# A change to a kernel

A Trainium2 kernel in Tile. Each change is traced through the code before it is run; then its result is given, and at the end why.

## The inputs

From the reference program:

~~~python
D_MODEL = 1024
BATCH = 1
SEQ = 512
DEPTH = 1
CHUNK = 64
N_MEM = 256
EPS = 1e-6
ROPE_THETA = 10000.0
NEG = -1e30
A_HEADS = 4
A_DK = 64
A_DV = 2 * A_DK
A_QK_W = A_HEADS * 2 * A_DK
A_WIDTH = A_HEADS * A_DV
Q_BLOCK = 128
B_HEADS = 8
B_DH = 64
B_WIDTH = B_HEADS * B_DH
B_LEFT_CHUNKS = 8
B_MAX_REL = 256
X_HEADS = 4
X_DH = D_MODEL // X_HEADS
D_FF = -(-(8 * D_MODEL) // (3 * 256)) * 256
OFF_QA = 0
OFF_KA = OFF_QA + A_QK_W
OFF_VA = OFF_KA + A_QK_W
OFF_QB = OFF_VA + A_WIDTH
OFF_KB = OFF_QB + B_WIDTH
OFF_VB = OFF_KB + B_WIDTH
OFF_GA = OFF_VB + B_WIDTH
OFF_GB = OFF_GA + D_MODEL
IN_COLS = OFF_GB + D_MODEL
DEPTH_2 = 2
QBLOCK = 64
N_EVEN = (DEPTH_2 + 1) // 2
N_ODD = DEPTH_2 // 2
A_HEADS_2 = 8
A_HEAD_DIM = 64
A_WIDTH_2 = A_HEADS_2 * A_HEAD_DIM
IDX_HEADS = 16
IDX_DIM = 64
TOPK_MAX = 256
REL_BUCKETS = 32
REL_MAX_DIST = 128
B_GROUPS = 8
B_GROUP_DIM = 64
B_WIDTH_2 = B_GROUPS * B_GROUP_DIM
B_CHUNK = 128
C_HEADS = 8
C_KEY_DIM = 128
C_VAL_DIM = 128
D_FF_2 = 2816
def setup_inputs(seed=0):
    out = dict(first_inputs(seed))
    for name, value in second_inputs(seed + 1).items():
        if name != "x":
            out[name + "_2"] = value
    return out
def setup_inputs(seed=0):
    import zlib
    import numpy as np
    out = dict(_drawn_inputs(seed))
    spreads = {}
    factors = {'rel_bias': 5.01,
     'norm_cross_g': 4.871,
     'norm_mem_g': 3.845,
     'ab_idx_k_norm_2': 196.992,
     'ab_b_s_2': 57.557,
     'ffn_conv_b_2': 21.002,
     'norm_ffn_g': 4.368,
     'rel_bias_2': 11.158,
     'hgrn_lb_2': 6.696,
     'ab_gmlp_norm_2': 24.859,
     'c_out_norm_2': 17.11,
     'ffn_norm_2': 8.0}
    for name, (base, spread) in spreads.items():
        noise = np.random.default_rng([zlib.crc32(name.encode()), seed]).standard_normal(out[name].shape)
        drawn = base * np.exp(spread * noise) if base else spread * noise
        out[name] = __import__('jax').numpy.asarray(drawn.astype(out[name].dtype))
    for name, factor in factors.items():
        out[name] = (out[name] * factor).astype(out[name].dtype)
    return out
~~~

## The kernel

This version passes the check below. Parts that the changes do not touch are left out, as marked.

~~~python
import math
from contextlib import ExitStack, contextmanager
import numpy as np
import concourse.bass as bass
import concourse.tile as tile
from concourse import mybir
F32 = mybir.dt.float32
F32R = mybir.dt.float32r
BF = mybir.dt.bfloat16
U8 = mybir.dt.uint8
AF = mybir.ActivationFunctionType
ALU = mybir.AluOpType
AX = mybir.AxisListType
P = 128
T = 512
D = 1024
KT = 8
NM = 256
FF = 2816
FT = 22
EPS = 1e-6
NEG = -1e30
CUT = 64
UNITS = {"x": 9, "o": 16, "c": 5, "t": 4, "g": 21, "h": 8, "a": 9, "y": 10}
WBUFS = 2
ZBUFS = 3
RBUFS = 3
RATE = {"a": 7, "b": 5, "x": 3.5, "i": 1, "s": 1.6, "d": 2, "h": 4.5}
HEAD_EVERY = 5
LEAD0 = 16, 8
LEAD = 6, 10
WARM = 11
MTAG = ["g"] * 18 + ["y"] * 10 + ["h"] * 8 + ["a"] * 8
GB = "hhhhgggg"
QK_B = (1, 0), (0, 0), (1, 1), (1, 2), (0, 1), (0, 2), (1, 3), (0, 3)
UPTO = 99
DUMPS = {}
VEC_COLS = {}
def vec_layout():
    cols, at = {}, 0
    for name, n in (
        ("norm_mix_g", 8), ("norm_cross_g", 8), ("norm_mem_g", 8), ("norm_ffn_g", 8),
        ("norm_final_g", 8), ("mix0", 8), ("mix1", 8), ("ffn0", 8), ("ffn1", 8),
        ("final2", 8), ("lb0", 8), ("lb1", 8), ("subln", 1), ("c_out", 1), ("ikn", 1), ("gmlp", 4),
        ("cw00", 44), ("cw01", 44), ("cw02", 44), ("cb0", 44),
        ("cw10", 44), ("cw11", 44), ("cw12", 44), ("cb1", 44),
    ):
        cols[name] = at
        at += n
    return cols, at
VC, NV = vec_layout()
def groups(n, head):
    return [(0, head)] + [(a, 1) for a in range(head, n)]
class Kern:
    def __init__(self, tc, ctx, d):
        self.tc, self.nc, self.d = tc, tc.nc, d
        self.ahead, self.slow = [], True
        self.line, self.owed = [], 0
        ctxp = lambda **k: ctx.enter_context(tc.tile_pool(**k))
        self.cp = ctxp(name="const", bufs=1)
        self.wp = ctxp(name="wts", bufs=2)
        self.up = ctxp(name="unit", bufs=1)
        self.sp = ctxp(name="small", bufs=16)
        self.bp = ctxp(name="bias", bufs=4)
        self.pg = ctxp(name="pg", bufs=4, space=bass.MemoryType.PSUM)
        self.ps = ctxp(name="ps", bufs=2, space=bass.MemoryType.PSUM)
        self.pt = ctxp(name="pt", bufs=1, space=bass.MemoryType.PSUM)
        self.po = ctxp(name="po", bufs=1, space=bass.MemoryType.PSUM)
        self.dp = ctxp(name="scratch", bufs=1, space=bass.MemoryType.DRAM)
    def u(self, name, tag, dt=F32):
        return self.up.tile([P, T], dt, name=name, tag="u" + tag, bufs=UNITS[tag])
    def small(self, name, n=4, parts=P):
        return self.sp.tile([parts, n], F32, name=name, tag=f"s{n}")
    def col(self, name, k=0):
        c = VC[name] + k
        return self.vecs[:, c:c + 1]
    def load(self, src):
        raw = self.wp.tile([P, 1024], F32, name="wraw", tag="wraw", bufs=RBUFS)
        w = src.shape[1]
        self.wdma = self.nc.sync.dma_start(raw[:, :w], src).ins
        return raw
    def stream(self, src, eng=None):
        nc = self.nc
        eng = eng or nc.vector
        w = src.shape[2]
        for c in range(src.shape[0]):
            raw = self.ahead.pop(0) if self.ahead else self.load(src[c])
            hi = self.wp.tile([P, 1024], F32R, name="whi", tag="whi", bufs=WBUFS)
            lo = self.wp.tile([P, 1024], F32R, name="wlo", tag="wlo", bufs=WBUFS)
            with self.tc.high_priority():
                step = w // 2 if self.slow else w
                for a in range(0, w, step):
                    p = slice(a, a + step)
                    nc.scalar.copy(hi[:, p], raw[:, p])
                    eng.tensor_tensor(lo[:, p], raw[:, p], hi[:, p], op=ALU.subtract)
                self.slow = False
            yield hi, lo
    def blocks(self, src, eng):
        for hi, lo in self.stream(src, eng):
            for b in range(0, 1024, P):
                yield hi[:, b:b + P], lo[:, b:b + P]
    def mm3(self, out, w, x, start, stop):
        mm = self.nc.tensor.matmul
        mm(out, w[0], x[0], start=start, stop=False)
        mm(out, w[0], x[1], start=False, stop=False)
        return mm(out, w[1], x[0], start=False, stop=stop).ins
    def fm(self, src, xs, evac, first=0, head=1, eng=None):
        kt = len(xs)
        blk = self.blocks(src, eng)
        for n0, g in groups(src.shape[0] * 8 // kt, head):
            pss = []
            for k in range(kt):
                for n in range(g):
                    while xs[k] is None:
                        yield False
                    w = xs[k][0].shape[1]
                    if k == 0:
                        pss.append(self.pg.tile([P, T], F32, name="pg", tag="pg"))
                    self.mm = self.mm3(pss[n][:, :w], next(blk), xs[k], k == 0, k == kt - 1)
                    if k == kt - 1:
                        evac(first + n0 + n, pss[n])
                    yield True
    def tm512(self, src, xs, evac, eng=None):
        nt = xs[0][0].shape[1] // P
        pss = [None] * nt
        for c, (hi, lo) in enumerate(self.stream(src, eng)):
            for j in range(nt):
                if c == 0:
                    pss[j] = self.pg.tile([P, T], F32, name="pg", tag="pg")
                ts = slice(j * P, j * P + P)
                for k in range(2):
                    xh, xl = xs[2 * c + k]
                    s = slice(k * 512, k * 512 + 512)
                    self.mm = self.mm3(pss[j], (xh[:, ts], xl[:, ts]), (hi[:, s], lo[:, s]),
                                       c == 0 and k == 0, c == 3 and k == 1)
                    if c == 3 and k == 1:
                        evac(j, pss[j])
                    yield True
    def run(self, *gens):
        for g in gens:
            for ok in g:
                assert ok
    def lead(self, gen, n):
        for _ in range(n):
            assert next(gen)
        return self.tc.issue_after(self.mm)
    def fill(self, n):
        self.owed = min(self.owed + n, 40)
        while self.owed >= 1 and self.line:
            ok = next(self.line[0], None)
            if ok is None:
                self.line.pop(0)
            elif ok:
                self.owed -= 1
            else:
                return
        if not self.line:
            self.owed = 0
    def finish(self, gen=None):
        while self.line and (gen is None or gen in self.line):
            g = self.line.pop(0)
            self.run(g)
            if g is gen:
                return
    def split(self, src, name, scale=None, n=T, tag="o", tag2=None):
        nc = self.nc
        h = self.u(name + "h", tag, F32R)
        l = self.u(name + "l", tag2 or tag, F32R)
        if scale is None:
            nc.scalar.copy(h[:, :n], src)
            nc.vector.tensor_tensor(l[:, :n], src, h[:, :n], op=ALU.subtract)
        else:
            nc.scalar.activation(h[:, :n], src, AF.Copy if isinstance(scale, float) else AF.Identity, scale=scale)
            nc.vector.scalar_tensor_tensor(l[:, :n], src, scale, h[:, :n].bitcast(F32),
                                           op0=ALU.mult, op1=ALU.subtract)
        return h[:, :n], l[:, :n]
# ... lines 177 to 190 left out
    def token_mean(self, acc, n=T, div=D, parts=P, eps=EPS):
        nc = self.nc
        nt = n // P
        ps = self.pt.tile([P, T], F32, name="pst", tag="pt")
        for j in range(nt):
            nc.tensor.matmul(ps[:, j:j + 1], acc[:parts, j * P:j * P + P], self.ones[:parts, 0:1],
                             start=True, stop=True)
        ms = self.small("ms")
        nc.vector.tensor_scalar(ms[:, :nt], ps[:, :nt], 1.0 / div, eps, op0=ALU.mult, op1=ALU.add)
        return ms
    def norm(self, gen, acc):
        with self.lead(gen, LEAD[0]):
            rs = self.rsqrt(self.token_mean(acc))
        dg = self.diag(rs)
        with self.lead(gen, LEAD[1]):
            return rs, self.bcast(rs, dg=dg)
    def rsqrt(self, ms, n=4):
        rs = self.small("rs", ms.shape[1])
        self.rs = self.nc.gpsimd.tensor_tensor(rs[:, :n], ms[:, :n], self.mhalf[:, :n], op=ALU.pow).ins
        return rs
    def diag(self, rs, n=T):
        nc, nt = self.nc, n // P
        out, rest = [], rs
        with self.tc.high_priority():
            for i in range(2):
                r = self.sp.tile([P, 4], F32R, name="rsr", tag="r4")
# ... lines 217 to 226 left out
    def bcast(self, rs, n=T, dg=None):
        nc = self.nc
        ps = self.pt.tile([P, T], F32, name="psb", tag="pt")
        for i, t in enumerate(dg or self.diag(rs, n)):
            nc.tensor.matmul(ps[:, :n], self.onesr, t[:, :n], start=i == 0, stop=i == 1)
        out = self.u("rsb", "c")
        nc.scalar.copy(out[:, :n], ps[:, :n])
        return out
    def along(self, rs, n):
        ps = self.pt.tile([P, T], F32, name="psb", tag="pt")
        for j in range(n // P):
            self.nc.tensor.matmul(ps[:, j * P:j * P + P], rs[:, j:j + 1].to_broadcast([P, P]), self.ident,
                                  start=True, stop=True)
        return ps
    def consts(self):
        nc, d = self.nc, self.d
        self.vecs = self.cp.tile([P, NV + 1], F32, name="vecs")
        self.ident = self.cp.tile([P, P], F32, name="ident")
        self.identb = self.cp.tile([P, P], BF, name="identb")
        self.ones = self.cp.tile([P, P], F32, name="ones")
        self.onesr = self.cp.tile([P, P], F32R, name="onesr")
        self.mhalf = self.cp.tile([P, 32], F32, name="mhalf")
        self.corner = self.cp.tile([P, CUT], BF, name="corner")
        self.zq, self.zn = [[self.cp.tile([P, P], F32R, name=f"zq{a}{n}") for n in range(ZBUFS)] for a in range(2)], 0
# ... lines 251 to 254 left out
        ps = self.ps.tile([P, T], F32, name="warm", tag="ps")
        for _ in range(WARM):
# ... lines 257 to 262 left out
    def more_consts(self):
        nc, d = self.nc, self.d
        nc.sync.dma_start(self.ident, d["ident"])
        nc.sync.dma_start(self.vecs[:, 8:NV], d["vecs"][:, 8:])
        nc.vector.tensor_copy(self.identb, self.ident)
    def toeplitz(self, ext):
        dr = self.dp.tile([8, 32, 768], F32, name="ext_dram")
        for c, e in enumerate(ext):
            self.nc.gpsimd.dma_start(dr[:, :, c * 384:c * 384 + 384], e[:, None, :].to_broadcast([8, 32, 384]))
        def load(h, mask):
            bt = self.bp.tile([P, 512], F32, name="bt", tag="bt")
            for a in range(4):
                src = bass.AP(tensor=dr.tensor, offset=dr.offset + h * 32 * 768 + 255 - 32 * a,
                              ap=[[767, 32], [1, 512]])
                with self.tc.issue_after(self.rs):
                    self.nc.gpsimd.dma_start(bt[32 * a:32 * a + 32], src)
            if mask:
                self.nc.gpsimd.memset(bt[:CUT, 512 - CUT:], NEG)
            return bt
        return load
    def bias_attention(self, qT, kT, v, load, masks, out, rate, packed=False):
        nc = self.nc
        st = {}
        def step(p, i):
            W = P * (i + 1)
# ... lines 288 to 292 left out
            for a in range(2):
                h, r = 2 * p + a, slice(64 * a, 64 * a + 64)
                ps = self.ps.tile([P, T], F32, name="psc", tag="ps")
# ... lines 296 to 314 left out
            for a in range(2):
                pt = self.pt.tile([P, T], F32, name="ptr", tag="pt")
# ... lines 317 to 323 left out
            if i == 0:
                st[p, "po"] = self.po.tile([P, T], F32, name="po", tag="po")
# ... lines 326 to 333 left out
        self.pipeline([step(p, i) for p in range(4) for i in range(4)], rate, 2)
    def pipeline(self, steps, rate, every=1):
        live, steps, r = [], list(steps), 0
        while live or steps:
            with self.tc.issue_after(self.mm), self.tc.high_priority():
                live = [g for g in live if next(g, self) is not self]
                if steps and r % every == 0:
                    s = steps.pop(0)
                    if next(s, self) is not self:
                        live.append(s)
            r += 1
            self.fill(rate)
# ... lines 346 to 358 left out
    def pack_k(self, z, tag):
        lo, out = self.u("kl", tag, F32R), []
        for a in (0, 64):
            t = self.u("khh", tag, F32R)
            for b in (0, 64):
                self.nc.scalar.copy(t[b:b + 64], z[a:a + 64])
            self.nc.vector.tensor_tensor(lo[a:a + 64], z[a:a + 64], t[a:a + 64], op=ALU.subtract)
            out.append((t, lo))
        return out
    def pad_q(self, q, a, i):
        z = self.zq[a // 64][self.zn % (2 * ZBUFS) // 2]
        self.zn += 1
        self.nc.gpsimd.tensor_copy(z[a:a + 64], q[a:a + 64, i * P:i * P + P])
        return z
    def score(self, ps, q, k, w, i, W, last=True):
        q = q[:, i * P:i * P + P]
        self.nc.tensor.matmul(ps[:, :W], q, k[0][:, :W], start=True, stop=False)
        self.nc.tensor.matmul(ps[:, :W], q if w is None else w, k[1][:, :W], start=False, stop=last)
    def to_feature(self, o, name, scale=None, tag="y"):
        nc = self.nc
        pt = self.pt.tile([P, T], F32, name="ptf", tag="pt")
        for f in range(4):
            nc.tensor.transpose(pt[:, f * P:f * P + P], o[:, f * P:f * P + P], self.ident)
        return self.split(pt, name, scale, tag=tag)
    def gelu2(self, u, t):
        nc = self.nc
        nc.scalar.activation(t, u, AF.Square, scale=math.sqrt(0.044715))
        nc.vector.scalar_tensor_tensor(t, t, 1.0, u, op0=ALU.add, op1=ALU.mult)
        nc.scalar.activation(t, t, AF.Tanh, scale=math.sqrt(2.0 / math.pi))
        nc.vector.scalar_tensor_tensor(t, t, 1.0, u, op0=ALU.add, op1=ALU.mult)
    def dump(self, name, tiles):
        if name in DUMPS:
            for k, t in enumerate(tiles):
                self.nc.sync.dma_start(self.d["dump_" + name][k], t)
    def mix(self):
# ... lines 394 to 397 left out
        raw = self.wp.tile([P, 1024], F32, name="wraw", tag="wraw", bufs=RBUFS)
# ... lines 399 to 413 left out
        def rope(dst, pack):
            def evac(n, ps):
                r, sw = self.u("rope", "y"), self.u("sw", "t")
                with self.tc.high_priority():
                    for b in range(0, P, 32):
                        nc.scalar.copy(sw[b:b + 32], ps[b ^ 32:(b ^ 32) + 32])
                    nc.vector.tensor_tensor(r, ps, cos, op=ALU.mult)
                    nc.vector.tensor_tensor(sw, sw, sin, op=ALU.mult)
                    nc.vector.tensor_tensor(r, r, sw, op=ALU.add)
                    dst[2 * n:2 * n + 2] = pack(r)
            return evac
        def tok(dst, nm):
            def evac(j, ps):
                t = self.u(nm, "g")
                nc.scalar.activation(t, ps, AF.Identity, scale=rst[:, j:j + 1])
                dst[j] = t
            return evac
        va = [None] * 4
        first = self.tm512(w[8:12], op, tok(va, "va"))
# ... lines 433 to 443 left out
        lv = self.u("lv", "a")[:, :256]
        nc.sync.dma_start(lv, bass.AP(tensor=d["lam"].tensor, offset=d["lam"].offset, ap=[[0, P], [1, 256]]))
        lp = self.u("lp", "a")
        ls = self.cp.tile([P, 4], F32, name="ls")
# ... lines 448 to 456 left out
        g8 = self.cp.tile([P, 1], F32, name="g8")
# ... lines 458 to 468 left out
        def step(h, i):
            W = P * (i + 1)
# ... lines 471 to 478 left out
            for c in range(2):
                ps = self.ps.tile([P, T], F32, name="psa", tag="ps")
# ... lines 481 to 494 left out
            pt = self.pt.tile([P, T], F32, name="pta", tag="pt")
# ... lines 496 to 500 left out
            if i == 0:
                st[h, "po"] = self.po.tile([P, T], F32, name="poa", tag="po")
# ... lines 503 to 514 left out
        qb, kb, vb = [None] * 8, [None] * 8, [None] * 4
        def heads(n, ps):
            key, p = QK_B[n]
            z = self.u("zb", "t")
            nc.vector.tensor_tensor(z, ps, rsb if key else rs8, op=ALU.mult)
            if key:
                kb[2 * p:2 * p + 2] = self.pack_k(z, "g")
            else:
                qb[2 * p:2 * p + 2] = self.pack_q(z, "yy" if p == 0 else "hh")
        tg = {}
        def gate(which, tag):
            def evac(n, ps):
                z = self.u("zg", tag[n])
                nc.vector.tensor_tensor(z, ps, rsb, op=ALU.mult)
                nc.scalar.activation(z, z, AF.Tanh, scale=0.5)
                tg[which, n] = z
            return evac
        mo = [None] * KT
        def merge(which):
            def evac(n, ps):
                m = tg[which, n]
                nc.vector.scalar_tensor_tensor(m, m, 1.0, ps, op0=ALU.add, op1=ALU.mult)
                if which == "b":
                    (nc.vector if n > 2 else nc.gpsimd).tensor_tensor(m, m, tg["a", n], op=ALU.add)
                    mo[n] = self.split(m, "mo", 0.5)
            return evac
        ybh = [None] * 4
        qk = self.fm(w[16:24], op, heads)
        self.line = pairs[3:6] + [self.tm512(w[12:16], op, tok(vb, "vb"))] + pairs[6:] + [
            qk, self.fm(w[24:32], op, gate("a", "g" * 8))]
        self.pipeline([step(h, i) for h in range(4) for i in range(4)], RATE["a"])
# ... lines 546 to 551 left out
    def head_norm(self, o, nh):
        nc = self.nc
        r3 = lambda a: a.rearrange("p (h e) -> p h e", h=nh)
        sq = self.u("hsq", "a")
        ss = self.small("hss", 4)
        nc.scalar.activation(sq, o, AF.Square)
        nc.vector.tensor_reduce(ss[:, :nh], r3(sq), axis=AX.X, op=ALU.add)
        nc.vector.tensor_scalar(ss[:, :nh], ss[:, :nh], 1.0 / P, EPS, op0=ALU.mult, op1=ALU.add)
        rs = self.rsqrt(ss, nh)
        nc.vector.tensor_tensor(r3(o), r3(o), rs[:, :nh, None].to_broadcast([P, nh, P]), op=ALU.mult)
    def residual_steps(self, w, op, xs, head=4):
        out = [None] * KT
        def evac(n, ps):
            t = self.u("x", "x")
            self.nc.vector.tensor_tensor(t, ps, xs[n], op=ALU.add)
            out[n] = t
        return out, self.fm(w, op, evac, 0, head)
    def residual(self, w, op, xs, name, head=1):
        out, steps = self.residual_steps(w, op, xs, head)
        self.run(steps)
        self.dump(name, out)
        return out
    def cross(self, xs):
# ... lines 575 to 580 left out
        mm = [me[k // 2][:, (k % 2) * NM:(k % 2) * NM + NM] for k in range(KT)]
# ... lines 582 to 593 left out
        def evk(n, ps):
            if n % 2 == 0:
                kt[n // 2] = self.u("kmem", "t")
            c = slice((n % 2) * NM, (n % 2) * NM + NM)
            nc.vector.tensor_tensor(kt[n // 2][:, c], ps[:, :NM], msb[:, :NM], op=ALU.mult)
            if n % 2:
                kt[n // 2] = self.split(kt[n // 2], "kmem", tag="g")
        def evv(half):
            def evac(j, ps):
                vt[j, half] = self.split(ps, "vmem", mst[:, j:j + 1], tag="g")
            return evac
# ... lines 605 to 620 left out
        qs = {}
        def evq(n, ps):
            t = self.u("qx", "t")
            nc.vector.tensor_tensor(t, ps, rsb, op=ALU.mult)
            qs[n] = self.split(t, "qx", tag="g")
# ... lines 626 to 629 left out
        self.line = prod + [com]
        def step(h, i):
            if i == 0:
                self.finish(prod[h])
            ps = self.ps.tile([P, T], F32, name="psx", tag="ps")
# ... lines 635 to 649 left out
            pt = self.pt.tile([P, T], F32, name="ptx", tag="pt")
# ... lines 651 to 659 left out
            for f in range(2):
                po = self.po.tile([P, T], F32, name="pox", tag="po")
# ... lines 662 to 666 left out
        self.pipeline([step(h, i) for h in range(4) for i in range(4)], RATE["x"])
# ... lines 668 to 670 left out
    def relative(self):
        nc, d = self.nc, self.d
        rb2 = self.cp.tile([32, 8], F32, name="rb2")
        nc.sync.dma_start(rb2, d["rb2"])
        ext = []
        for c in range(2):
# ... lines 677 to 679 left out
            ps = self.pt.tile([P, T], F32, name="pse", tag="pt")
# ... lines 681 to 692 left out
        def evac(n, ps):
            if n % 2 == 0:
                z = self.u("zf", "t")
                nc.vector.tensor_tensor(z, ps, rsb, op=ALU.mult)
                nc.scalar.activation(z, z, AF.Silu)
                nc.gpsimd.tensor_tensor(z, z, rsb, op=ALU.mult)
                hold[n // 2] = z
            else:
                z = hold.pop(n // 2)
                nc.vector.tensor_tensor(z, ps, z, op=ALU.mult)
                m.append(self.split(z, "m", tag=MTAG[2 * len(m)], tag2=MTAG[2 * len(m) + 1]))
# ... lines 704 to 709 left out
    def gather(self, xs):
        nc, d = self.nc, self.d
        gg = self.cp.tile([P, 8], F32, name="gg")
# ... lines 713 to 718 left out
        iw = self.cp.tile([P, 64], F32, name="iw")
        def evi(n, ps):
            if n:
                iq.extend(self.pack_q(ps, "hy"))
                return
            raw = self.u("ikraw", "a")
            nc.vector.tensor_tensor(raw[:80], ps[:80], rsb[:80], op=ALU.mult)
            sq = self.u("iksq", "t")
            nc.scalar.activation(sq[:64], raw[:64], AF.Square)
            ikb = self.bcast(self.rsqrt(self.token_mean(sq, T, 64, 64)))
            ik = self.u("ik", "t")
            nc.vector.scalar_tensor_tensor(ik[:64], raw[:64], self.col("ikn")[:64], ikb[:64],
                                           op0=ALU.mult, op1=ALU.mult)
            kh, kl = self.u("ikh", "a", F32R), self.u("ikl", "a", F32R)
            for a in (0, 64):
                nc.scalar.copy(kh[a:a + 64], ik[:64])
                nc.vector.tensor_tensor(kl[a:a + 64], ik[:64], kh[:64], op=ALU.subtract)
            pw = self.pt.tile([P, T], F32, name="psw", tag="pt")
            for j in range(4):
                nc.tensor.transpose(pw[:, j * 16:j * 16 + 16], raw[64:80, j * P:j * P + P], self.ident[64:80, 64:80])
            for j in range(4):
                nc.vector.tensor_scalar(iw[:, j * 16:j * 16 + 16], pw[:, j * 16:j * 16 + 16], rst[:, j:j + 1],
                                        1.0 / 32.0, op0=ALU.mult, op1=ALU.mult)
            idx["k"] = kh, kl
        q, k, v = [None] * 8, [None] * 8, [None] * 4
        def evq(n, ps):
            z = self.u("zq", "t")
            with self.tc.high_priority():
                nc.vector.tensor_tensor(z, ps, rs8, op=ALU.mult)
                q[2 * n:2 * n + 2] = self.pack_q(z, "yy")
        def evk(n, ps):
            z = self.u("zk", "t")
            with self.tc.high_priority():
                nc.vector.tensor_tensor(z, ps, rsb, op=ALU.mult)
                k[2 * n:2 * n + 2] = self.pack_k(z, "g")
        def evv(j, ps):
            t = self.u("v2", "g")
            nc.scalar.activation(t, ps, AF.Identity, scale=rst[:, j:j + 1])
            v[j] = t
# ... lines 758 to 769 left out
        self.line = [gen, self.fm(w[9:13], op, evq, eng=nc.gpsimd),
                     self.fm(w[13:17], op, evk, eng=nc.gpsimd),
                     self.tm512(w[17:21], op, evv, nc.gpsimd)]
        masks = [(self.corner, CUT)] + [None] * 3
        acc = {}
        def score(i, h):
            W = P * (i + 1)
            ps = self.ps.tile([P, T], F32, name="psi", tag="ps")
# ... lines 778 to 789 left out
        def select(i, r):
            W = P * (i + 1)
            a = acc[i][:, :W]
            m8 = self.small("m8", 8)
            nc.vector.max(m8, a)
            nc.vector.match_replace(a, m8, a, -3e38)
            if r == 15:
                mk = self.u("mk", "c", BF)
                nc.vector.tensor_scalar(mk[:, :W], a, -2e38, NEG, op0=ALU.is_gt, op1=ALU.mult)
                masks[i] = (mk[:, :W], 0)
# ... lines 800 to 831 left out
        def evg(j, ps):
            u, t = self.u("vu", "t"), self.u("vg", "g")
            nc.scalar.activation(u, ps, AF.Identity, scale=rst[:, j:j + 1])
            self.gelu2(u, t)
            nc.scalar.activation(u, t, AF.Square, scale=0.5, accum_out=vss[:, j:j + 1])
            vg[j] = t
        yb = [None] * 4
        def evu(n, ps):
            if n == 0:
                nc.vector.tensor_scalar(vss, vss, 1.0 / 512.0, EPS, op0=ALU.mult, op1=ALU.add)
                vrs = self.rsqrt(vss)
                for j in range(4):
# ... lines 844 to 847 left out
            pv = self.ps.tile([P, T], F32, name="pvg", tag="ps")
            for b in range(4):
                for half in range(2):
                    g = 2 * n + half
                    nc.tensor.matmul(pv[64 * half:64 * half + 64, b * P:b * P + P],
                                     vg[b][:, g * 64:g * 64 + 64], wst[g], start=True, stop=True)
            y = self.u("yg", "t")
            r3 = lambda t: t.rearrange("p (b i) -> p b i", b=4)
            nc.vector.scalar_tensor_tensor(r3(y), r3(pv), self.col("gmlp", n),
                                           bs[:, n:n + 1, :].to_broadcast([P, 4, P]), op0=ALU.mult, op1=ALU.add)
            nc.gpsimd.tensor_tensor(y, y, u, op=ALU.mult)
            yb[n] = self.split(y, "yb2", 0.5, tag="h")
        ya = [None] * 4
        part, first = self.residual_steps(d["ab_out"][:4], yb, xs)
        out, second = self.residual_steps(d["ab_out"][4:], ya, part)
        self.line = [self.tm512(w[21:25], op, evg, nc.gpsimd), self.fm(w[25:29], op, evu), first, second]
        self.bias_attention(q, k, v, self.load_rel, masks, ya, RATE["d"], True)
        self.finish()
        self.dump("x2_mix0", out)
        return out
    def conv_ffn(self, xs, l):
# ... lines 869 to 872 left out
        def evac(n, ps):
# ... lines 874 to 878 left out
            for sh, j in ((2, 0), (1, 1)):
                nc.vector.scalar_tensor_tensor(y[:, sh:], z[:, :T - sh], self.col(f"cw{l}{j}", f), y[:, sh:],
                                               op0=ALU.mult, op1=ALU.add)
            if n % 2 == 0:
                nc.scalar.activation(y, y, AF.Silu)
                hold[n // 2] = y
            else:
                nc.vector.tensor_tensor(y, y, hold.pop(n // 2), op=ALU.mult)
                m.append(self.split(y, "m2", tag=MTAG[2 * len(m)], tag2=MTAG[2 * len(m) + 1]))
        gen = self.fm(d[f"ffn_up{l}"], op, evac, 0, 4)
        rsb = self.norm(gen, acc)[1]
        self.run(gen)
        return m
    def recur(self, xs):
# ... lines 893 to 896 left out
        lbs = self.cp.tile([P, 48], F32, name="lbs")
        l0, l1 = (self.vecs[:, VC[n]:VC[n] + 8] for n in ("lb0", "lb1"))
        part = lambda a: lbs[:, 8 * a:8 * a + 8]
        tt = nc.vector.tensor_tensor
        tt(part(0), l0, l1, op=ALU.max)
        tt(part(1), l0, part(0), op=ALU.subtract)
        tt(part(2), l1, part(0), op=ALU.subtract)
        nc.scalar.activation(lbs[:, 8:24], lbs[:, 8:24], AF.Exp)
        tt(part(3), part(1), part(2), op=ALU.add)
        nc.vector.reciprocal(part(3), part(3))
        tt(part(1), part(1), part(3), op=ALU.mult)
        tt(part(2), part(2), part(3), op=ALU.mult)
        tt(part(4), part(1), part(2), op=ALU.add)
        tt(part(4), part(4), part(1), op=ALU.subtract)
        nc.vector.tensor_scalar(part(5), part(4), -1.0, 1.0, op0=ALU.mult, op1=ALU.add)
        lm = self.cp.tile([P, 256], U8, name="lm")
        st = self.u("lvst", "a")[:, :256]
        with self.tc.issue_after(self.wdma):
            nc.sync.dma_start(st, d["levels"])
        nc.vector.tensor_copy(lm, st)
        levels = self.cp.tile([P, 6, 4, 32], U8, name="levels")
        nc.vector.tensor_copy(levels, lm[:, 64:].rearrange("p (l t) -> p l t", l=6)[:, :, None].to_broadcast([P, 6, 4, 32]))
        abuf = self.u("abuf", "c")
        with self.tc.issue_after(self.rs):
            nc.gpsimd.memset(abuf, 0.0)
            ab = [self.cp.tile([P, 4, P], F32, name=f"ab{n}") for n in range(2)]
            for t in ab:
                nc.gpsimd.memset(t[64:, :, :64], 0.0)
        it = {}
        on = [None] * 8
        def evi(half):
            def evac(j, ps):
                t = self.u("itok", "g")
                nc.scalar.activation(t, ps, AF.Identity, scale=rst[:, j:j + 1])
                it[half, j] = t
            return evac
        zs = {}
        def evfq(n, ps):
            z = self.u("zfq", "g")
            nc.vector.tensor_tensor(z, ps, rsb, op=ALU.mult)
            zs[n] = z
        def grow(ks, qs, dec, m):
            v4 = lambda t: t.rearrange("p (n a m) -> p n a m", a=2, m=m)
            d2 = dec.rearrange("p (n a) -> p n a", a=2)
            w = [P, T // (2 * m), m]
            nc.vector.tensor_tensor(v4(ks)[:, :, 0], v4(ks)[:, :, 0], d2[:, :, 1:2].to_broadcast(w), op=ALU.mult)
            nc.vector.tensor_tensor(v4(qs)[:, :, 1], v4(qs)[:, :, 1], d2[:, :, 0:1].to_broadcast(w), op=ALU.mult)
        def head(h):
            hc = slice((h % 4) * P, (h % 4) * P + P)
            itok = [it[h // 4, j][:, hc] for j in range(4)]
            zf, zq = zs[2 * h], zs[2 * h + 1]
            nc.scalar.activation(zf, zf, AF.Sigmoid)
            sq = self.u("sgq", "h")
            nc.scalar.activation(sq, zq, AF.Sigmoid)
            q = zq
            nc.gpsimd.tensor_tensor(q, q, sq, op=ALU.mult)
            g = zf
            nc.vector.tensor_scalar(g, g, part(5)[:, h:h + 1], part(4)[:, h:h + 1], op0=ALU.mult, op1=ALU.add)
            ks = self.u("ks", "h")
            nc.vector.tensor_scalar(ks, g, -1.0, 1.0, op0=ALU.mult, op1=ALU.add)
            qs = self.u("qs", "h")
            nc.vector.tensor_tensor(qs, q, g, op=ALU.mult)
            dt = self.u("dt", "a")
            dec, at, w = [g], 0, T
            while w > 4:
                w //= 2
                pair = dec[-1].rearrange("p (n a) -> p n a", a=2)
                dec.append(dt[:, at:at + w])
                nc.gpsimd.tensor_tensor(dec[-1], pair[:, :, 0], pair[:, :, 1], op=ALU.mult)
                at += w
            yield
            A = abuf[:, (h % 2) * 256:(h % 2) * 256 + 256]
            for lv in range(7):
                if lv > 1:
                    grow(ks, qs, dec[lv - 2], 1 << (lv - 2))
                m = 1 << max(lv - 1, 0)
                second = lambda t: t.rearrange("p (n a m) -> p n a m", a=2, m=m)[:, :, 1]
                n = 32 if lv else 64
                ps = self.ps.tile([P, T], F32, name="pl", tag="ps")
                for c in range(8):
                    r, s = (c % 2) * 64, slice(c * 64, c * 64 + 64)
                    nc.tensor.matmul(ps[r:r + 64, (c // 2) * n:(c // 2) * n + n], ks[:, s],
                                     second(qs[:, s]) if lv else q[:, s], start=True, stop=True)
                if lv:
                    yield
                    v3 = lambda t: t.rearrange("p (n m) -> p n m", m=m)
                    nc.vector.copy_predicated(second(A), v3(levels[:, lv - 1].rearrange("p j t -> p (j t)")),
                                              v3(ps[:, :4 * n]))
                else:
                    r3 = lambda t: t.rearrange("p (j t) -> p j t", j=4)
                    nc.vector.copy_predicated(r3(A), lm[:, None, :64].to_broadcast([P, 4, 64]), r3(ps[:, :4 * n]))
            grow(ks, qs, dec[5], 32)
            ps = self.ps.tile([P, T], F32, name="pl", tag="ps")
            for j in range(4):
                nc.tensor.matmul(ps[:64, j * 64:j * 64 + 64], ks[:, j * P:j * P + 64], qs[:, j * P + 64:j * P + P],
                                 start=True, stop=True)
            yield
            AB = ab[h % 2]
            r3 = lambda t: t.rearrange("p (j t) -> p j t", j=4)
            nc.scalar.copy(AB[:64, :, 64:], r3(ps[:64, :256]))
            nc.scalar.copy(AB[:64, :, :64], r3(A[:64]))
            nc.scalar.copy(AB[64:, :, 64:], r3(A[64:]))
            grow(ks, qs, dec[6], 64)
            yield
            pt = self.pt.tile([P, T], F32, name="ptk", tag="pt")
            for j in range(3):
                nc.tensor.transpose(pt[:, j * P:j * P + P], ks[:, j * P:j * P + P], self.ident)
            kst = self.u("kst", "a")
            nc.scalar.copy(kst[:, :384], pt[:, :384])
            S = self.u("S", "a")
            sl = lambda j: S[:, j * P - P:j * P]
            yield
            pu = self.ps.tile([P, T], F32, name="pu", tag="ps")
            for j in range(3):
                s = slice(j * P, j * P + P)
                nc.tensor.matmul(pu[:, s], kst[:, s], itok[j], start=True, stop=True)
            nc.vector.tensor_copy(sl(1), pu[:, :P])
            for j in (1, 2):
                nc.vector.scalar_tensor_tensor(sl(j + 1), sl(j), dec[7][:, j:j + 1], pu[:, j * P:j * P + P],
                                               op0=ALU.mult, op1=ALU.add)
            yield
            po = self.po.tile([P, T], F32, name="poh", tag="po")
            for j in range(4):
                s = slice(j * P, j * P + P)
                nc.tensor.matmul(po[:, s], AB[:, j], itok[j], start=True, stop=j == 0)
                if j:
                    nc.tensor.matmul(po[:, s], qs[:, s], sl(j), start=False, stop=True)
            o = self.u("ho", "y")
            nc.scalar.copy(o, po)
            self.head_norm(o, 4)
            yield
            on[h] = o
        fq = [self.fm(w[8 + 2 * h:10 + 2 * h], op, evfq, 2 * h) for h in range(8)]
        ti = [self.tm512(w[4 * half:4 * half + 4], op, evi(half)) for half in range(2)]
        y = [None] * 8
        sg = [None] * 8
        def evg(h, ps):
            z = sg[h] = self.u("zg2", "g")
            nc.vector.tensor_tensor(z, ps, rsb, op=ALU.mult)
            sg2 = self.u("sg2", "a")
            nc.scalar.activation(sg2, z, AF.Sigmoid)
            nc.gpsimd.tensor_tensor(z, z, sg2, op=ALU.mult)
            out_head(h)
        def out_head(h):
            z = sg[h]
            if z is None or on[h] is None:
                return
            pt = self.pt.tile([P, T], F32, name="pto", tag="pt")
            for j in range(4):
                nc.tensor.transpose(pt[:, j * P:j * P + P], on[h][:, j * P:j * P + P], self.ident)
            nc.vector.scalar_tensor_tensor(z, pt, self.col("c_out"), z, op0=ALU.mult, op1=ALU.mult)
            y[h] = self.split(z, "yh", tag="g", tag2="h")
        out, steps = self.residual_steps(d["c_out"], y, xs)
        rst, rsb = self.norm(ti[0], acc)
        self.run(ti[0])
        self.line = fq[:4] + [ti[1]] + fq[4:] + [self.fm(w[24:32], op, evg), steps]
        def heads(h):
            self.finish(ti[h // 4])
            self.finish(fq[h])
            yield from head(h)
            out_head(h)
        self.pipeline([heads(h) for h in range(8)], RATE["h"], HEAD_EVERY)
        self.finish()
        self.dump("x2_mix1", out)
        return out
    def last(self, w, m, xs, out):
        nc = self.nc
        xg, acc = [], []
        def gained(x, n, tag):
            t = self.u("xfin", tag)[:, :x.shape[1]]
            nc.scalar.activation(t, x, AF.Identity, scale=self.col("final2", n))
            return t
        def evac(n, ps):
            t = self.u("x", "x")
            nc.vector.tensor_tensor(t, ps, xs[n], op=ALU.add)
            sq = self.u("sq", "t")
            nc.scalar.activation(sq, t, AF.Square)
            if acc:
                nc.vector.tensor_tensor(acc[0], acc[0], sq, op=ALU.add)
            else:
                acc.append(sq)
            xg.append(gained(t, n, "o"))
        self.run(self.fm(w[:-3], m, evac))
        H = T // 2
        for half in range(2):
            c = slice(half * H, half * H + H)
            def evac_last(_, ps):
                n = KT - 1
                t, sq = self.u("x7", "c")[:, :H], self.u("sq7", "c")[:, :H]
                nc.vector.tensor_tensor(t, ps[:, :H], xs[n][:, c], op=ALU.add)
                nc.scalar.activation(sq, t, AF.Square)
                pt = self.pt.tile([P, T], F32, name="pst", tag="pt")
                for j in range(2):
                    for a, stop in ((acc[0][:, c], False), (sq, True)):
                        nc.tensor.matmul(pt[:, j:j + 1], a[:, j * P:j * P + P], self.ones[:, 0:1],
                                         start=not stop, stop=stop)
                ms = self.small("ms")
                nc.vector.tensor_scalar(ms[:, :2], pt[:, :2], 1.0 / D, EPS, op0=ALU.mult, op1=ALU.add)
                xl = gained(t, n, "c")
                ps = self.along(self.rsqrt(ms, 2), H)
                rsb = self.u("rsb", "c")
                nc.scalar.copy(rsb[:, :H], ps[:, :H])
                for k in range(KT):
                    o = self.u("fin", "g")[:, :H]
                    eng, r = (nc.gpsimd, rsb) if k in (2, 5) else (nc.vector, ps)
                    eng.tensor_tensor(o, xg[k][:, c] if k < n else xl, r[:, :H], op=ALU.mult)
                    (nc.scalar if k % 2 else nc.sync).dma_start(out[k][:, c], o)
            self.run(self.fm(w[-3:], [(h[:, c], l[:, c]) for h, l in m], evac_last))
def body(tc, d, out):
    with ExitStack() as ctx:
        K = Kern(tc, ctx, d)
# ... lines 1108 to 1119 left out
        if UPTO >= 7:
            m = K.conv_ffn(xs, 1)
            K.last(d["ffn_down1"], m, xs, out)
        else:
            for k in range(KT):
                K.nc.sync.dma_start(out[k], xs[k])
def fm(w, head=1):
    k, n = w.shape
    w = w.reshape(k // P, P, n // P, P)
    w = np.concatenate([w[:, :, a:a + g].transpose(0, 2, 1, 3).reshape(-1, P, P) for a, g in groups(n // P, head)])
    w = np.concatenate([w, np.zeros((-len(w) % 8, P, P), w.dtype)])
    return w.reshape(-1, 8, P, P).transpose(0, 2, 1, 3).reshape(-1, P, 1024)
def tm(w):
    k, n = w.shape
    return w.reshape(k // 256, 2, P, n // 512, 512).transpose(3, 0, 2, 1, 4).reshape(-1, P, 1024)
def pair(a, b):
    k, n = a.shape
    return np.stack([a.reshape(k, n // P, P), b.reshape(k, n // P, P)], 2).reshape(k, 2 * n)
def prep(x, mem, norm_mix_g, w_in, lam_q1, lam_k1, lam_q2, lam_k2, subln_g, rel_bias, w_up_a, w_up_b,
# ... lines 1139 to 1142 left out
    f = np.float32
    c = lambda v: np.ascontiguousarray(v.reshape(-1, P).T)
    a = {}
    a["xT"] = x[0].T.reshape(KT, P, T)
# ... lines 1147 to 1199 left out
    lv = [(s // (2 * m) == t[:, :32] // m) & (s // m % 2 == 0) for m in (1, 2, 4, 8, 16, 32)]
# ... lines 1201 to 1207 left out
def kernel(**inputs):
# ... lines 1209 to 1213 left out
    for name, a in arrays.items():
        d[name] = nc.dram_tensor("in_" + name, a.shape, mybir.dt.from_np(a.dtype), kind="ExternalInput").ap()
    for name, shape in DUMPS.items():
        d["dump_" + name] = nc.dram_tensor("dump_" + name, shape, F32, kind="ExternalOutput").ap()
    out = nc.dram_tensor("out_d", (KT, P, T), F32, kind="ExternalOutput").ap()
# ... lines 1219 to 1223 left out
~~~

## The check

Each version is built for the chip and then run in the instruction-level simulator with its race detector on. The run must end, and the outputs must be finite and agree with the reference within bounds. A version can fail by a data race, a semaphore race, a deadlock, NaN or inf, wrong values, a read of memory that it has not written, or a refusal by the build. The simulator fills memory that was never written with NaN and refuses most reads of bytes that still belong to an earlier tile. Tile gives a tile its slot at its first write; tiles of one tag take their slots in the order in which the code first writes them, while other ready work may be reordered; a deadlock over slots is found when the kernel is built.

## Change 1, to the kernel above

~~~diff
--- before.py
+++ after.py
@@ -25,8 +25,8 @@
 WBUFS = 2
 ZBUFS = 3
 RBUFS = 3
-RATE = {"a": 7, "b": 5, "x": 3.5, "i": 1, "s": 1.6, "d": 2, "h": 4.5}
-HEAD_EVERY = 5
+RATE = {"a": 7, "b": 5, "x": 3.5, "i": 1, "s": 1.6, "d": 2, "h": 5.5}
+PAIR_EVERY = 8
 LEAD0 = 16, 8
 LEAD = 6, 10
 WARM = 11
@@ -914,8 +914,8 @@
         with self.tc.issue_after(self.wdma):
             nc.sync.dma_start(st, d["levels"])
         nc.vector.tensor_copy(lm, st)
-        levels = self.cp.tile([P, 6, 4, 32], U8, name="levels")
-        nc.vector.tensor_copy(levels, lm[:, 64:].rearrange("p (l t) -> p l t", l=6)[:, :, None].to_broadcast([P, 6, 4, 32]))
+        levels = self.cp.tile([P, 6, 8, 32], U8, name="levels")
+        nc.vector.tensor_copy(levels, lm[:, 64:].rearrange("p (l t) -> p l t", l=6)[:, :, None].to_broadcast([P, 6, 8, 32]))
         abuf = self.u("abuf", "c")
         with self.tc.issue_after(self.rs):
             nc.gpsimd.memset(abuf, 0.0)
@@ -932,72 +932,105 @@
             return evac
         zs = {}
         def evfq(n, ps):
-            z = self.u("zfq", "g")
+            z = zs[n] = self.u("zfq", "g")
+            h = n // 2
             nc.vector.tensor_tensor(z, ps, rsb, op=ALU.mult)
-            zs[n] = z
+            if n % 2:
+                sq = self.u("sgq", "a")
+                nc.scalar.activation(sq, z, AF.Sigmoid)
+                nc.gpsimd.tensor_tensor(z, z, sq, op=ALU.mult)
+            else:
+                nc.scalar.activation(z, z, AF.Sigmoid)
+                nc.vector.tensor_scalar(z, z, part(5)[:, h:h + 1], part(4)[:, h:h + 1], op0=ALU.mult, op1=ALU.add)
         def grow(ks, qs, dec, m):
             v4 = lambda t: t.rearrange("p (n a m) -> p n a m", a=2, m=m)
             d2 = dec.rearrange("p (n a) -> p n a", a=2)
             w = [P, T // (2 * m), m]
             nc.vector.tensor_tensor(v4(ks)[:, :, 0], v4(ks)[:, :, 0], d2[:, :, 1:2].to_broadcast(w), op=ALU.mult)
             nc.vector.tensor_tensor(v4(qs)[:, :, 1], v4(qs)[:, :, 1], d2[:, :, 0:1].to_broadcast(w), op=ALU.mult)
-        def head(h):
+        def pair(h):
+            ks, qs, dec = [], [], []
+            for a in range(2):
+                g, q = zs[2 * (h + a)], zs[2 * (h + a) + 1]
+                ks.append(self.u("ks", "h"))
+                nc.vector.tensor_scalar(ks[a], g, -1.0, 1.0, op0=ALU.mult, op1=ALU.add)
+                qs.append(self.u("qs", "h"))
+                nc.vector.tensor_tensor(qs[a], q, g, op=ALU.mult)
+                dt = self.u("dt", "t")
+                dec.append([g])
+                at, w = 0, T
+                while w > 4:
+                    w //= 2
+                    two = dec[a][-1].rearrange("p (n a) -> p n a", a=2)
+                    dec[a].append(dt[:, at:at + w])
+                    nc.gpsimd.tensor_tensor(dec[a][-1], two[:, :, 0], two[:, :, 1], op=ALU.mult)
+                    at += w
+            yield
+            qf = [zs[2 * (h + a) + 1] for a in range(2)]
+            def second(t, m):
+                return t.rearrange("p (n a m) -> p n a m", a=2, m=m)[:, :, 1]
+            def scores(lv, behind=None):
+                m = 1 << max(lv - 1, 0)
+                n = 32 if lv else 64
+                ps = self.ps.tile([P, T], F32, name="pl", tag="ps")
+                for a in (1, 0):
+                    with self.tc.issue_after(behind or self.mm):
+                        for c in range(8):
+                            r, s, at = (c % 2) * 64, slice(c * 64, c * 64 + 64), (4 * a + c // 2) * n
+                            behind_next = nc.tensor.matmul(
+                                ps[r:r + 64, at:at + n], ks[a][:, s],
+                                second(qs[a][:, s], m) if lv else qf[a][:, s], start=True, stop=True).ins
+                    behind = behind_next
+                return ps, behind
+            def keep(lv, ps):
+                v3 = lambda t: t.rearrange("p (n m) -> p n m", m=m)
+                m = 1 << max(lv - 1, 0)
+                if lv:
+                    nc.vector.copy_predicated(second(abuf, m), v3(levels[:, lv - 1].rearrange("p j t -> p (j t)")),
+                                              v3(ps[:, :256]))
+                else:
+                    r3 = lambda t: t.rearrange("p (j t) -> p j t", j=8)
+                    nc.vector.copy_predicated(r3(abuf), lm[:, None, :64].to_broadcast([P, 8, 64]), r3(ps))
+            ps, behind = scores(1)
+            keep(0, scores(0, behind)[0])
+            yield
+            for lv in range(2, 7):
+                keep(lv - 1, ps)
+                for a in range(2):
+                    grow(ks[a], qs[a], dec[a][lv - 2], 1 << (lv - 2))
+                ps, _ = scores(lv)
+                yield
+            keep(6, ps)
+            ps, behind = self.ps.tile([P, T], F32, name="pl", tag="ps"), self.mm
+            for a in range(2):
+                grow(ks[a], qs[a], dec[a][5], 32)
+            for a in (1, 0):
+                with self.tc.issue_after(behind):
+                    for j in range(4):
+                        behind_next = nc.tensor.matmul(
+                            ps[:64, a * 256 + j * 64:a * 256 + j * 64 + 64], ks[a][:, j * P:j * P + 64],
+                            qs[a][:, j * P + 64:j * P + P], start=True, stop=True).ins
+                behind = behind_next
+            yield
+            r3 = lambda t: t.rearrange("p (j t) -> p j t", j=4)
+            for a in range(2):
+                c = slice(a * 256, a * 256 + 256)
+                nc.scalar.copy(ab[a][:64, :, 64:], r3(ps[:64, c]))
+                nc.scalar.copy(ab[a][:64, :, :64], r3(abuf[:64, c]))
+                nc.scalar.copy(ab[a][64:, :, 64:], r3(abuf[64:, c]))
+                grow(ks[a], qs[a], dec[a][6], 64)
+            yield
+            first, other = [tail(h + a, ks[a], qs[a], dec[a], ab[a]) for a in range(2)]
+            next(first)
+            yield
+            for _ in range(3):
+                next(first, None)
+                next(other)
+                yield
+            next(other, None)
+        def tail(h, ks, qs, dec, AB):
             hc = slice((h % 4) * P, (h % 4) * P + P)
             itok = [it[h // 4, j][:, hc] for j in range(4)]
-            zf, zq = zs[2 * h], zs[2 * h + 1]
-            nc.scalar.activation(zf, zf, AF.Sigmoid)
-            sq = self.u("sgq", "h")
-            nc.scalar.activation(sq, zq, AF.Sigmoid)
-            q = zq
-            nc.gpsimd.tensor_tensor(q, q, sq, op=ALU.mult)
-            g = zf
-            nc.vector.tensor_scalar(g, g, part(5)[:, h:h + 1], part(4)[:, h:h + 1], op0=ALU.mult, op1=ALU.add)
-            ks = self.u("ks", "h")
-            nc.vector.tensor_scalar(ks, g, -1.0, 1.0, op0=ALU.mult, op1=ALU.add)
-            qs = self.u("qs", "h")
-            nc.vector.tensor_tensor(qs, q, g, op=ALU.mult)
-            dt = self.u("dt", "a")
-            dec, at, w = [g], 0, T
-            while w > 4:
-                w //= 2
-                pair = dec[-1].rearrange("p (n a) -> p n a", a=2)
-                dec.append(dt[:, at:at + w])
-                nc.gpsimd.tensor_tensor(dec[-1], pair[:, :, 0], pair[:, :, 1], op=ALU.mult)
-                at += w
-            yield
-            A = abuf[:, (h % 2) * 256:(h % 2) * 256 + 256]
-            for lv in range(7):
-                if lv > 1:
-                    grow(ks, qs, dec[lv - 2], 1 << (lv - 2))
-                m = 1 << max(lv - 1, 0)
-                second = lambda t: t.rearrange("p (n a m) -> p n a m", a=2, m=m)[:, :, 1]
-                n = 32 if lv else 64
-                ps = self.ps.tile([P, T], F32, name="pl", tag="ps")
-                for c in range(8):
-                    r, s = (c % 2) * 64, slice(c * 64, c * 64 + 64)
-                    nc.tensor.matmul(ps[r:r + 64, (c // 2) * n:(c // 2) * n + n], ks[:, s],
-                                     second(qs[:, s]) if lv else q[:, s], start=True, stop=True)
-                if lv:
-                    yield
-                    v3 = lambda t: t.rearrange("p (n m) -> p n m", m=m)
-                    nc.vector.copy_predicated(second(A), v3(levels[:, lv - 1].rearrange("p j t -> p (j t)")),
-                                              v3(ps[:, :4 * n]))
-                else:
-                    r3 = lambda t: t.rearrange("p (j t) -> p j t", j=4)
-                    nc.vector.copy_predicated(r3(A), lm[:, None, :64].to_broadcast([P, 4, 64]), r3(ps[:, :4 * n]))
-            grow(ks, qs, dec[5], 32)
-            ps = self.ps.tile([P, T], F32, name="pl", tag="ps")
-            for j in range(4):
-                nc.tensor.matmul(ps[:64, j * 64:j * 64 + 64], ks[:, j * P:j * P + 64], qs[:, j * P + 64:j * P + P],
-                                 start=True, stop=True)
-            yield
-            AB = ab[h % 2]
-            r3 = lambda t: t.rearrange("p (j t) -> p j t", j=4)
-            nc.scalar.copy(AB[:64, :, 64:], r3(ps[:64, :256]))
-            nc.scalar.copy(AB[:64, :, :64], r3(A[:64]))
-            nc.scalar.copy(AB[64:, :, 64:], r3(A[64:]))
-            grow(ks, qs, dec[6], 64)
-            yield
             pt = self.pt.tile([P, T], F32, name="ptk", tag="pt")
             for j in range(3):
                 nc.tensor.transpose(pt[:, j * P:j * P + P], ks[:, j * P:j * P + P], self.ident)
@@ -1026,6 +1059,7 @@
             self.head_norm(o, 4)
             yield
             on[h] = o
+            out_head(h)
         fq = [self.fm(w[8 + 2 * h:10 + 2 * h], op, evfq, 2 * h) for h in range(8)]
         ti = [self.tm512(w[4 * half:4 * half + 4], op, evi(half)) for half in range(2)]
         y = [None] * 8
@@ -1052,10 +1086,9 @@
         self.line = fq[:4] + [ti[1]] + fq[4:] + [self.fm(w[24:32], op, evg), steps]
         def heads(h):
             self.finish(ti[h // 4])
-            self.finish(fq[h])
-            yield from head(h)
-            out_head(h)
-        self.pipeline([heads(h) for h in range(8)], RATE["h"], HEAD_EVERY)
+            self.finish(fq[h + 1])
+            yield from pair(h)
+        self.pipeline([heads(h) for h in range(0, 8, 2)], RATE["h"], PAIR_EVERY)
         self.finish()
         self.dump("x2_mix1", out)
         return out
~~~

### Trace

1. Hunks, in order.
   - `RATE["h"]` goes from 4.5 to 5.5, and `PAIR_EVERY = 8` replaces `HEAD_EVERY`.
   - `levels` grows from `[P, 6, 4, 32]` to `[P, 6, 8, 32]` U8.
   - `evfq` now does the sigmoid, the bounds and q's gating. It takes `sgq` from tag `a`.
   - `head` becomes `pair`: two heads share one `ps` bank per level and all of `abuf`; `ks`/`qs` use tag `h`, `dt` uses tag `t`. `tail` holds the per-head end.
   - `tail` calls `out_head(h)`; `heads` finishes `fq[h + 1]` and runs for h = 0, 2, 4, 6.

2. Space. `levels` adds 768 bytes per partition. `UNITS` is unchanged, so `dt` and `sgq` only move between existing slots. The total cannot be formed exactly, since some `small` tiles lie in omitted lines.

3. New names.
   - `fq[h]` has `first=2 * h`, so n = 2h is the forget part and n = 2h+1 is q. In `evfq`, `h = n // 2` picks the right bound column. `part(4)` and `part(5)` are written before any `evfq` runs.
   - `pair(h)` reads `zs[2h]..zs[2h+3]` after `finish(fq[h + 1])`, which runs every earlier generator in the line.
   - Local `pair` hides the module function only inside `recur`.
   - `tail` and `out_head` are bound before the pipeline calls them.

4. Are the level layouts consistent?
   - Level 0 has n = 64, so `at = (4*a + c//2)*64`. Head a fills columns 256a to 256a+255, even c on partitions 0-63 and odd c on 64-127. All 512 columns are written before `keep(0)` reads `r3(ps)` as `[P, 8, 64]`.
   - Levels 1 to 6 have n = 32, filling columns 0-255. `second(abuf, m)` has 512/(2m) groups of m, 256 elements, matching `levels[:, lv - 1]` (8×32) and `ps[:, :256]`.
   - The corner writes `ps[:64]` for both 256-column halves, and the copies read those halves. No unwritten PSUM word is read.

5. Is the order of `grow` kept? `scores(1)` and `scores(0)` are emitted before any `grow`, as levels 0 and 1 had none before. At lv 2, `dec[0]` with m = 1 is applied before `scores(2)`; at lv 6, `dec[4]` with 16. The corner follows `dec[5]` with 32, and the tail follows `dec[6]` with 64. `keep(0)` precedes `keep(1)`. Values agree with the old sequence.

6. PSUM flags: every score matmul is a closed group (`start=True, stop=True`). The Trainium skill's PSUM page says `first_mm` clears written-bits over bank and quadrant but leaves data, so neighbouring columns survive. Nothing accumulates in this bank.

7. Yields of a pair: one after `dec`, one after `keep(0)`, five in the loop, one after the corner, one after the copies, then four with tails. That is 14 calls: pair 0 in rounds 0-13, pair 1 in 8-21, pair 2 in 16-29, pair 3 in 24-37. `tail` yields three times, so `first` ends at its fourth call and `other` at the final `next(other, None)`; bare `next(other)` runs three times and never overruns.

8. Can `abuf` or `ab` be overwritten early? Pair 0 reads `abuf` last in round 8; pair 1 writes it in round 9. `ab[a]` is last read by pair 0 in rounds 11-12 and rewritten in round 16. These are tile accesses, and Tile adds the write-after-read waits. The zeroed quarter of `ab` stays untouched.

9. Tags `ps`, two slots, and `t`, four slots. In call 2 a pair holds levels 1 and 0 together; afterwards at most one tile crosses each yield. In round 10, pair 1 holds one and pair 0's `pu` takes the other, freed by the copies in the same call. Pair 0's corner bank is freed in round 8, before pair 1's scores in round 9. For `t`, two overlapping pairs hold four `dt`; no other printed pipeline step of `recur` takes `t`.

10. Tag `h`, eight slots: two pairs hold exactly eight. Does a `yh` low half come in first?
    - After round 0 the line is fq2, fq3 (16 each), ti1 (32), fq4 to fq7 (16 each), gates (64), residual (64).
    - After round 15, 88 steps are spent. In round 16 `finish(fq[5])` advances to 96. Eight more fills of 5.5 give 140 before round 24. This assumes less than one step of `owed` left over; omitted pipeline lines set it.
    - Gates start at 129, so `evg(0)` comes at 136 and emits `y[0]`'s low half before pair 3 starts. Pair 2 holds four, so `ks6`, `qs6`, `ks7` fit, and `qs7` must wait.

11. Is that wait a cycle? Pair 3's first score matmul takes a = 1 and needs `qs7`; pair 2's later `pu` is behind it in tag `ps`. A release that needed `pu` would deadlock. However, `ks4` is last read by the `ptk` transposes in tail 4's first part, in round 25. Those use `pt` and `kst`, no `ps` tile, and need pair 2's finished `grow`. So `ks4` frees, `qs7` is written, and the scores proceed. The wait closes.

12. Later low halves: y1, y2, y3 take slots of `ks5`, `qs4`, `qs5`; y4 waits for `ks6`, freed by tail 6's transposes in round 33. Those issue after `self.mm`. Could that be a residual matmul that reads y4? The line is at about 189.5 before round 33, still gates; residual k = 4 starts at 209, after round 35. Tail 7's transposes in round 34 follow position 195, which reads only y0. Tail 7's last matmuls, in round 36, follow position 206, which reads y3. No cycle.

13. Other tags. `g` (21): eight `itok` with at most twelve live `zfq`; heads 0 and 1 release theirs by round 2. Later, four `itok` plus gates and high halves stay within the count as `zfq` ends. `a`: `sgq` is freed at once; `kst` and `S` take four. `y`: `ho` needs at most eight of ten.

14. Ordering edges: `behind` always names an earlier matmul, so the chain is acyclic. `out_head` runs from `tail` or `evg`, whichever is second, once per head. `copy_predicated` on VectorE has one PSUM input, and GpSimd operands are SBUF.

15. Weighing. No certain fault was found. The riskiest new access is `qs7`'s slot in tag `h`, closed by the `ptk` transposes reading `ks` before `pu` is needed. The remaining risk is a deadlock if omitted lines leave a larger `owed`, or the unseen space total. The forecast is a pass.

Verdict before the run: it passes the check (chance of passing: 75 in 100).

### Result

The version passed the check. It also gave the right result on a Trainium2 chip.

## Why change 1 passed

A near version deadlocked:

~~~text
DeadlockException: Deadlock detected!
Tile qs_14611 (needed by I-14612, InstTensorTensor from kernel.py::958) is waiting for a slot of tag 'uh' of pool 'unit' (bufs=8); all of that tag's slots are held by ks_14597, ks_14609, qs_14078, qs_14090, qs_14599, yhl_14415, yhl_14505, yhl_14565.
Tile poh_14880 (needed by I-14881, InstMatmult from kernel.py::1054) is waiting for a slot of tag 'po' of pool 'po' (bufs=1); all of that tag's slots are held by poh_14798.
Tile whi_15111 (needed by I-15113, InstTensorCopy from kernel.py::94) is waiting for a slot of tag 'whi' (without tag= or offset=, a tile's tag is its name) of pool 'wts' (bufs=2); all of that tag's slots are held by whi_15002, whi_15057.
[cut]
~~~

From that version to this one:

~~~diff
--- before.py
+++ after.py
@@ -26,5 +26,5 @@
 ZBUFS = 3
 RBUFS = 3
-RATE = {"a": 7, "b": 5, "x": 3.5, "i": 1, "s": 1.6, "d": 2, "h": 6.5}
+RATE = {"a": 7, "b": 5, "x": 3.5, "i": 1, "s": 1.6, "d": 2, "h": 5.5}
 PAIR_EVERY = 8
 LEAD0 = 16, 8
~~~

The tight place is tag `h`, with eight slots for `ks`, `qs` and the low halves from `self.split(z, "yh", tag="g", tag2="h")`. `RATE["h"]` sets how many low halves precede the last pair.

At 5.5, sixteen fills give 88 steps, `self.finish(fq[h + 1])` lifts them to 96, and eight more fills give 140. Gates start after 128 and take eight steps each, so only gate 0 is done. One low half and pair 2's four tiles leave room for `ks6`, `qs6`, `ks7`. `qs7` takes the slot of `ks4`, freed by the `ptk` transposes, which need no `ps` tile.

At 6.5, 24 fills give 156 steps: three gates, matching `yhl_14415`, `yhl_14505` and `yhl_14565`. `qs_14611` then waits on `qs_14078` or `qs_14090`, likely pair 2's. Their last readers are the `poh` matmuls with `sl(j)`, which need `pu`. In the code `pu` comes after pair 3's score tiles in tag `ps`, and the first score matmul (`for a in (1, 0)`) reads `qs_14611`. `poh_14798` held with `poh_14880` waiting fits; the `pu` wait itself is likely, as the message is cut. The deciding rule, first writes of a tag in code order, is the stated check's.

The trace in hindsight. The forecast was right. Steps 10 and 11 decided it: 140 steps, one low half, and `ks4` released before `pu` is needed all recount. Step 10 left `owed` at the start as an assumption. The near message limits it: exactly three halves at 6.5 fits 156 steps plus less than 4, which at 5.5 the `finish` to 96 absorbs. Step 2's space total rested on left-out lines; the build settles it. Step 12's later halves came out as counted, in that no deadlock was found. Two low halves before the last pair: not run.

To carry over. When a change alters a filler rate beside a pipeline sharing a slot tag, count the filler tiles that take slots before each step's tiles, and check that the tile whose release is needed has no reader behind the waiting instruction in another tag.
